# A change to a kernel

A Trainium2 kernel in raw Bass. Each change is traced through the code before it is run; then its result is given, and at the end why.

## The inputs

From the reference program:

~~~python
D_MODEL = 1024
BATCH = 1
SEQ = 512
DEPTH = 2
N_MIXERS = 4
HEAD_DIM = 64
ROPE_THETA = 10000.0
NORM_EPS = 1e-6
PLE_DIM = 256
Q_BLOCK = 128
NEG_INF = -1e30
DIFF_HEADS = D_MODEL // (2 * HEAD_DIM)
DIFF_VDIM = 2 * HEAD_DIM
DIFF_IN = 4 * DIFF_HEADS * HEAD_DIM + DIFF_HEADS * DIFF_VDIM
DIFF_OUT = DIFF_HEADS * DIFF_VDIM
DIFF_LAMBDA_STD = 0.1
NSA_HEADS = D_MODEL // HEAD_DIM
NSA_GROUPS = 4
NSA_CMP_LEN = 32
NSA_CMP_STRIDE = 16
NSA_CMP_HIDDEN = 128
NSA_SLC_BLOCK = 64
NSA_TOPN = 16
NSA_N_LOCAL = 2
NSA_WINDOW = 512
NSA_Q_CHUNK = 16
NSA_FORCE_BONUS = 1e4
NSA_IN = NSA_HEADS * HEAD_DIM + 6 * NSA_GROUPS * HEAD_DIM + 3 * NSA_HEADS
NSA_OUT = NSA_HEADS * HEAD_DIM
MOBA_HEADS = D_MODEL // HEAD_DIM
MOBA_BLOCK = 256
MOBA_TOPK = 3
MOBA_Q_CHUNK = 8
MOBA_IN = 3 * MOBA_HEADS * HEAD_DIM
MOBA_OUT = MOBA_HEADS * HEAD_DIM
DIL_PATTERNS = ((128, 1), (512, 4), (2048, 16))
DIL_HEADS = 8
DIL_Q_BLOCK = 64
DIL_IN = len(DIL_PATTERNS) * 3 * DIL_HEADS * HEAD_DIM
~~~

The reference program's inputs, by name, type and shape:

~~~text
x: float32 [1, 512, 1024]
p: float32 [2, 1, 512, 256]
positions: int32 [1, 512]
norm_gains: float32 [2, 4, 1024]
ple_norm_g: float32 [2, 1024]
ple_gate_w: float32 [2, 1024, 1024]
ple_proj_w: float32 [2, 256, 1024]
ffn_w_up: float32 [2, 1024, 5632]
ffn_conv_w: float32 [2, 3, 5632]
ffn_conv_b: float32 [2, 5632]
ffn_w_down: float32 [2, 2816, 1024]
diff_w_in: float32 [1, 1024, 3072]
diff_w_out: float32 [1, 1024, 1024]
diff_lam_q1: float32 [1, 64]
diff_lam_k1: float32 [1, 64]
diff_lam_q2: float32 [1, 64]
diff_lam_k2: float32 [1, 64]
diff_subln_g: float32 [1, 128]
nsa_w_in: float32 [1, 1024, 2608]
nsa_w_out: float32 [1, 1024, 1024]
nsa_ck_pos: float32 [1, 32, 64]
nsa_ck_w1: float32 [1, 32, 64, 128]
nsa_ck_w2: float32 [1, 128, 64]
nsa_cv_pos: float32 [1, 32, 64]
nsa_cv_w1: float32 [1, 32, 64, 128]
nsa_cv_w2: float32 [1, 128, 64]
moba_w_in: float32 [0, 1024, 3072]
moba_w_out: float32 [0, 1024, 1024]
dil_w_in: float32 [0, 1024, 4608]
dil_w_out: float32 [0, 512, 1024]
~~~

## The kernel

This version passes the check below. Parts that the changes do not touch are left out, as marked.

~~~python
from contextlib import ExitStack, contextmanager
import math
import numpy as np
import concourse.bass as bass
import concourse.mybir as mybir
F32 = mybir.dt.float32
F32R = mybir.dt.float32r
BF16 = mybir.dt.bfloat16
I32 = mybir.dt.int32
ALU = mybir.AluOpType
ACT = mybir.ActivationFunctionType
AX = mybir.AxisListType
P = 128
SEQ = 512
D = 1024
TT = SEQ // P
KT = D // P
HEAD = 64
HALF = D // 2
# ... lines 20 to 24 left out
NEWTON = 3
DIFF_HEADS = D // (2 * HEAD)
LAMBDA_INIT = 0.8 - 0.6 * math.exp(-0.3 * 0)
GROUPS = 4
GHEADS = D // HEAD // GROUPS
# ... lines 30 to 38 left out
RING = 4
RAW = 2
PLAN, _at = {}, 0
for _name, _n in (("v", 8), ("qk", 2 * DIFF_HEADS), ("out0", 8), ("up0", 2 * FT), ("down0", FT),
                  ("gate0a", 4), ("ple0", 2), ("gate0b", 4),
                  ("cmp", GROUPS), ("branch", 1), ("group", 4 * GROUPS), ("out1", 8), ("up1", 2 * FT),
                  ("down1", FT), ("gate1a", 4), ("ple1", 2), ("gate1b", 4)):
    PLAN[_name] = _at
    _at += _n
UNITS = _at
# ... lines 49 to 53 left out
PI_2 = float(np.float32(TWO_PI - PI_1))
PI_3 = float(np.float32(TWO_PI - PI_1 - PI_2))
ROUND = 1.5 * 2.0 ** 23
PI_MAX = float(np.nextafter(np.float32(math.pi), np.float32(0)))
# ... lines 58 to 63 left out
    def link(self, ins):
        self.step(ins)
        self.engine.wait_ge(self.sem, self.base + self.n)
    def wait(self, last):
        self.engine.wait_ge(self.sem, self.base + self.n - last)
    @contextmanager
    def loop(self, start, end, per):
        before = self.base + self.n
        with self.engine.Fori(start, end) as i:
            self.base, self.n = before + per * (i - start), 0
            yield i
            assert self.n == per, (self.n, per)
        self.base, self.n = before + per * (end - start), 0
def trunk(nc, x_in, w_in, const_in, gain_in, conv_in, subln_in, lam_in, pos_in, pT_in, w1_in,
          cpos_in, w2_in, out):
    ctx = ExitStack()
    with ctx:
        def sb(name, shape, dt=F32, on=ctx):
            return on.enter_context(nc.sbuf_tensor(name, shape, dt))
        x = sb("x", [P, TT, D])
        nT_hi = sb("nT_hi", [P, KT, SEQ], F32R)
        nT_lo = sb("nT_lo", [P, KT, SEQ], F32R)
        w_raw = [sb(f"w_raw{i}", [P, D]) for i in range(RAW)]
        w_hi = [sb(f"w_hi{i}", [P, D], F32R) for i in range(RING)]
        w_lo = [sb(f"w_lo{i}", [P, D], F32R) for i in range(RING)]
        cosT = sb("cosT", [P, SEQ])
        sinT = sb("sinT", [P, SEQ])
        g_pre = sb("g_pre", [P, D])
        g_post = sb("g_post", [P, D])
        xn = sb("xn", [P, D])
        ident = sb("ident", [P, P])
        ident_b = sb("ident_b", [P, P], BF16)
        causal_b = sb("causal_b", [P, P], BF16)
        conv = sb("conv", [P, 4 * 2 * FT])
# ... lines 98 to 103 stand in the diff
        subg = sb("subg", [P, 1])
        neg_lam = sb("neg_lam", [P, 1])
        lam = sb("lam", [P, 4])
        junk = sb("junk", [P, D], BF16)
        y0 = sb("y0", [P, TT, HALF])
        nm = sb("nm", [P, TT, 2])
        sums = sb("sums", [P, 2, TT, 2])
        st1 = sb("st1", [P, 4])
        osum = sb("osum", [P, 3, TT])
        coef = sb("coef", [P, 2, TT])
        st2 = sb("st2", [P, 2, TT, 2])
        cst = sb("cst", [P, 3, TT * GHEADS])
        def overlay(*parts):
            with ExitStack() as on:
                return [sb(*part, on=on) for part in parts]
        const, pos_i, ang, turn, xn0, red, lam_v, lam_p = overlay(
            ("const", [P, C_ALL], F32), ("pos_i", [P, SEQ], I32), ("ang", [P, SEQ], F32),
            ("turn", [P, SEQ], F32), ("xn0", [P, TT, D], F32), ("red", [P, SEQ], F32), ("lam_v", [P, 4, HEAD], F32), ("lam_p", [P, 2, HEAD], F32))
        (V, oT0_hi, oT0_lo, qT0, qT1, kT0, kT1, sh, t1, t2, q_sh, q_t1, pr, amix, pT, o_raw, o_nrm, o_sq) = overlay(
            ("V", [P, TT, D], F32), ("oT0_hi", [P, KT, SEQ], F32R), ("oT0_lo", [P, KT, SEQ], F32R),
            ("qT0", [P, SEQ], F32), ("qT1", [P, SEQ], F32), ("kT0", [P, SEQ], F32), ("kT1", [P, SEQ], F32),
            ("sh", [P, SEQ], F32), ("t1", [P, SEQ], F32), ("t2", [P, SEQ], F32),
            ("q_sh", [P, SEQ], F32), ("q_t1", [P, SEQ], F32),
            ("pr", [P, 2, 2, SEQ], F32), ("amix", [P, 2, SEQ], F32), ("pT", [P, 2, SEQ], F32),
            ("o_raw", [P, TT, P], F32), ("o_nrm", [P, TT, P], F32), ("o_sq", [P, TT, P], F32))
        qT, kT = [qT0, qT1], [kT0, kT1]
        hT_hi, hT_lo = overlay(("hT_hi", [P, FT, SEQ], F32R), ("hT_lo", [P, FT, SEQ], F32R))
        pe_raw, pe_hi, pe_lo, sg = overlay(
            ("pe_raw", [P, 2, SEQ], F32), ("pe_hi", [P, 2, SEQ], F32R), ("pe_lo", [P, 2, SEQ], F32R),
            ("sg", [P, TT, HALF], F32))
        keep1 = [("oT1_hi", [P, KT, SEQ], F32R), ("oT1_lo", [P, KT, SEQ], F32R),
                 ("kcmp", [P, GROUPS, N_PAD], F32), ("kc", [P, GROUPS, 2, N_PAD], F32R), ("Vblk", [P, GROUPS, GHEADS * HEAD], F32),
                 ("gates", [P, TT, 3 * D // HEAD], F32)]
        (oT1_hi, oT1_lo, kcmp, kc, Vblk, gates, w1k, w1v, KR, VR, hid_k, hid_v, w2, cbias, gT, ksh, kt1) = overlay(
            *keep1, ("w1k", [P, CMP_LEN // 2, CMP_HIDDEN], F32), ("w1v", [P, CMP_LEN // 2, CMP_HIDDEN], F32),
            ("KR", [P, CMP_STRIDE // 2, GROUPS + 1, N_PAD], F32), ("VR", [P, CMP_STRIDE // 2, GROUPS + 1, N_PAD], F32),
            ("hid_k", [P, GROUPS, N_PAD], F32), ("hid_v", [P, GROUPS, N_PAD], F32),
            ("w2", [P, 2, HEAD], F32), ("cbias", [P, 2], F32), ("gT", [P, SEQ], F32),
            ("ksh", [HEAD, SEQ], F32), ("kt1", [HEAD, SEQ], F32))
        (_, _, _, _, _, _, cm, Vg, vT, Kh, Kl, Q0, Q1, Q2, Q3, gp, gpT, sc, pc, pcT, oc,
         og) = overlay(
            *[("again_" + n, s, d) for n, s, d in keep1],
            ("cm", [P, 2, TT * N_PAD], F32),
            ("Vg", [P, TT, P + HEAD], F32), ("vT", [P, SEQ], F32),
            ("Kh", [P, 2, SEQ], F32R), ("Kl", [P, 2, SEQ], F32R),
            ("Q0", [P, SEQ], F32R), ("Q1", [P, SEQ], F32R), ("Q2", [P, SEQ], F32R), ("Q3", [P, SEQ], F32R),
            ("gp", [P, 2, 2, SEQ], F32), ("gpT", [P, 2, 2, SEQ], F32),
            ("sc", [P, TT, GHEADS, N_PAD], F32), ("pc", [P, TT, GHEADS, N_PAD], F32),
            ("pcT", [P, TT, P], F32), ("oc", [P, TT, GHEADS, HEAD], F32),
            ("og", [P, TT, P], F32))
        Q = [Q0, Q1, Q2, Q3]
        gsh, gt1 = xn[:, 0:SEQ], xn[:, SEQ:2 * SEQ]
        opair = y0
        banks_a = ctx.enter_context(nc.psum_tensor("banks_a", [P, 4, 512], F32))
        banks_b = ctx.enter_context(nc.psum_tensor("banks_b", [P, 4, 512], F32))
        A, B = [banks_a[:, n, :] for n in range(4)], [banks_b[:, n, :] for n in range(4)]
        names = """
# ... lines 161 to 167 stand in the diff
        aff_done gateconv_done conv_done gelu_done h_done hhi_done hlo_done
        ple_in pehi_done pelo_done sig_done xhalf_done
        cmpw_in kr_done shifted_done gsig_done gatesT_done hid_done gelc_done kv_done kvc_done kchi_done kclo_done pad_ready cm_in
        groupkv_done ghi_done glo_done gkx_done vT_done vTt_done vg_done
        csc_done cexp_in cexp_done cp_done cpT_done cpTc_done coc_done oc_done
        gscores_done gnegmax_done gprobs_done gT_done gpTa_done gpTv_done gpv_done
        oread_done opair_done goT_done goThi_done goTlo_done
        out_done chain_act chain_dve chain_pool
        """.split()
        S = {n: ctx.enter_context(nc.semaphore(n)) for n in names}
        block = ctx.enter_context(nc.Block())
        def tok(t):
            return slice(t * P, (t + 1) * P)
        def side(m):
            return slice(m * HEAD, (m + 1) * HEAD)
        def by_token(cols, odd):
            return cols.rearrange("p (n j o) -> p o j n", j=CMP_STRIDE // 2, o=2)[:, odd, :, :]
        def xT_banks(q, t):
            return ((A[0], A[1]), (A[2], A[3]), (B[0], B[1]), (B[2], B[3]))[t] if q == 0 else (B[0], B[1])
        def normed(q, t):
            return xn0[:, t, :] if q == 0 else xn[:, :]
        @block.sync
        def _(sp):
            for t in range(TT):
                sp.dma_start(x[:, t, :], x_in[:, t, :]).then_inc(S[f"x_in{t}"], 16)
                if t < RAW:
                    sp.dma_start(w_raw[t][:, :], w_in[t, :, :]).then_inc(S[f"w_in{t}"], 16)
            with sp.Fori(1, UNITS // RAW) as i:
# ... lines 196 to 199 left out
            for u in range(UNITS // RAW * RAW, UNITS):
                sp.wait_ge(S["w_lo_done"], u + 1 - RAW)
                sp.dma_start(w_raw[u % RAW][:, :], w_in[u, :, :]).then_inc(S[f"w_in{u % RAW}"], 16)
            for t in range(TT):
                sp.wait_ge(S["x_updated"], 4 * (3 * LAYERS - 1) + t + 1)
# ... lines 205 to 207 left out
        def _(pool):
# ... lines 209 to 212 left out
            def low(k, slot, u1):
                pool.wait_ge(S["w_hi_done"], u1)
                pool.tensor_tensor(w_lo[slot][:, :], w_raw[k % RAW][:, :], w_hi[slot][:, :].bitcast(F32),
                                   ALU.subtract).then_inc(S["w_lo_done"], 1)
            def lows(start, end):
                whole = (end - start) // RING
                with pool.Fori(0, whole) as i:
                    for k in range(RING):
                        low(start + k, (start + k) % RING, start + i * RING + (k + 1))
                for u in range(start + whole * RING, end):
                    low(u, u % RING, u + 1)
            def o_normed(h):
                pool.wait_ge(S["ovar_done"], h + 1)
                v, e, y = osum[:, 0, :], osum[:, 1, :], osum[:, 2, :]
                link(pool.tensor_tensor(v, v, coef[:, 0, :], ALU.mult))
                for n in range(NEWTON):
                    link(pool.tensor_tensor(e, y, y, ALU.mult))
                    link(pool.tensor_tensor(e, e, v, ALU.mult))
                    link(pool.tensor_tensor(e, e, coef[:, 1, :], ALU.add))
                    last = pool.tensor_tensor(y, y, e, ALU.mult)
                    if n < NEWTON - 1:
                        link(last)
                last.then_inc(S["orinv_done"], 1)
                pool.wait_ge(S["orinv_done"], h + 1)
                pool.wait_ge(S["oraw_done"], h + 1)
                pool.tensor_tensor(o_nrm[:, :, :], o_raw[:, :, :], y.unsqueeze(2).broadcast_to([P, TT, P]),
                                   ALU.mult).then_inc(S["onrm_done"], 1)
            def query_rope(h, p):
                pool.wait_ge(S["qhalf_done"], h - 1)
                link(pool.tensor_tensor(q_sh[:, :], q_sh[:, :], sinT[:, :], ALU.mult))
                pool.tensor_tensor(qT[p][:, :], q_t1[:, :], q_sh[:, :], ALU.add).then_inc(S["qrope_done"], 1)
            ahead = PLAN["qk"] + RING + 4
            lows(0, ahead)
            with chain.loop(0, (DIFF_HEADS - 2) // 2, 2 * (4 * NEWTON + 1)) as i:
                for p in range(2):
                    u = ahead + 2 * p
                    low(u, u % RING, u + 4 * i + 1)
                    query_rope(2 * i + (p + 2), p)
                    o_normed(2 * i + p)
# ... lines 252 to 258 stand in the diff
            link = chain.link
            def signal(ins, name, value):
                ins.then_inc(S[name], 1)
                act.wait_ge(S[name], value)
            def w_high(u, i=0, per=0):
                if u >= UNITS:
                    return
                if u >= RING:
                    act.wait_ge(S["units_done"], u + 1 - RING + per * i)
                act.wait_ge(S[f"w_in{u % RAW}"], 16 * (u // RAW + 1) + 16 * (per // RAW) * i)
                act.activation(w_hi[u % RING][:, :], w_raw[u % RAW][:, :], ACT.Copy).then_inc(S["w_hi_done"], 1)
            def square(src, accum):
                return act.activation(junk[:, 0:src.shape[-1]], src, ACT.Square, scale=D ** -0.5, accum_out=accum)
            def root(q, t):
                signal(act.activation(std[:, t:t + 1], ss[:, 1, t:t + 1], ACT.Sqrt, bias=ss[:, 0, t:t + 1]), "std_done",
                       4 * q + t + 1)
            def root_table():
                act.activation(std[:, TT:TT + 1], eps[:, :], ACT.Sqrt)
            def first_stats(t):
                link(square(x[:, t, 0:HALF], ss[:, 2, t:t + 1]))
                link(act.activation(ss[:, 0, t:t + 1], ss[:, 2, t:t + 1], ACT.Identity, bias=eps[:, :]))
            def stats(q, t):
                act.wait_ge(S["x_updated"], 4 * (q - 1) + t + 1)
                link(square(x[:, t, HALF:D], ss[:, 1, t:t + 1]))
                root(q, t)
            def input_stats(t):
                act.wait_ge(S[f"x_in{t}"], 16)
                link(square(x[:, t, :], ss[:, 1, t:t + 1]))
                root(0, t)
            def nT_high(q, t):
                for b, bank in enumerate(xT_banks(q, t)):
                    act.wait_ge(S["xT_done"], 8 * q + 2 * t + b + 1)
                    signal(act.activation(nT_hi[:, 4 * b:4 * b + 4, tok(t)],
                                          bank.rearrange("p (k n) -> p k n", k=4), ACT.Copy),
                           "nhi_done", 8 * q + 2 * t + b + 1)
            def gains(q, r):
                if q:
                    act.wait_ge(S["nlo_done"], 8 * q)
                act.dma_start(g_pre[:, :], gain_in[GAINS * (q // 3) + 2 * (q % 3), :, :]).then_inc(S["gain_in"], 16)
                if r is not None:
                    act.dma_start(g_post[:, :], gain_in[GAINS * (r // 2) + 1 + 2 * (r % 2), :, :])\
                        .then_inc(S["gpost_in"], 16)
            def output_norm(r, phase, name, n, q, asked=0):
                U = PLAN[name]
                for k in range(asked, n // 2):
                    w_high(U + k + RING)
                act.wait_ge(S["units_done"], U + n // 2)
                for t in range(TT):
                    signal(square(B[t], yss[:, 0, t:t + 1]), "ysq_done", 4 * r + t + 1)
                    link(act.activation(yst[:, 0, t:t + 1], yss[:, 0, t:t + 1], ACT.Identity, bias=eps[:, :]))
                root_table()
                for k in range(n // 2, n - 4):
                    w_high(U + k + RING)
                def y_stats(t):
# ... lines 313 to 316 left out
                    link(square(A[t], yss[:, 1, t:t + 1]))
                    signal(act.activation(yst[:, 1, t:t + 1], yss[:, 1, t:t + 1], ACT.Sqrt, bias=yst[:, 0, t:t + 1]),
                           "ystd_done", 4 * r + t + 1)
                def x_stats(t):
                    act.wait_ge(S["xfirst_done"], 4 * r + t + 1)
                    first_stats(t)
                    stats(q, t)
# ... lines 324 to 339 left out
            def mlp(layer, name):
                U = PLAN[name]
                def pair(i, p, peeled):
# ... lines 343 to 352 left out
                    w_high(U + RING + 2 * p, i, RING)
# ... lines 354 to 357 left out
                    w_high(U + RING + 2 * p + 1, i, RING)
# ... lines 359 to 364 left out
                    for p in range(2):
                        pair(i, p, False)
            def embed(layer, q, phase):
                Ua, Up, Ub = (PLAN[f"gate{layer}a"], PLAN[f"ple{layer}"], PLAN[f"gate{layer}b"])
                act.wait_ge(S["units_done"], Ua)
                act.dma_start(pe_raw[:, :, :], pT_in[layer, :, :, :]).then_inc(S["ple_in"], 16)
                act.wait_ge(S["ple_in"], 16 * (layer + 1))
                signal(act.activation(pe_hi[:, :, :], pe_raw[:, :, :], ACT.Copy), "pehi_done", layer + 1)
                for k in range(4):
                    w_high(Ua + k + RING)
                def sigmoid(half, t, bank):
                    signal(act.activation(sg[:, t, :], bank[t][:, :], ACT.Sigmoid), "sig_done",
                           8 * layer + 4 * half + t + 1)
                for t in range(TT):
                    sigmoid(0, t, A)
                for k in range(2):
                    w_high(Up + k + RING)
                def second(t):
                    if t < TT - 1:
                        act.wait_ge(S["tile_done"], 3 * phase + t + 1)
                    else:
                        act.wait_ge(S["units_done"], Ub + 4)
                    act.wait_ge(S["xhalf_done"], 4 * layer + t + 1)
                    sigmoid(1, t, B)
                if layer == LAYERS - 1:
                    for t in range(TT):
                        second(t)
                    return
# ... lines 393 to 411 stand in the diff
            act.dma_start(const[:, :], const_in).then_inc(S["consts_in"], 16)
            gains(0, 0)
            act.wait_ge(S["consts_ready"], 2)
            root_table()
            input_stats(0)
            w_high(0)
            input_stats(1)
            nT_high(0, 0)
            w_high(1)
            input_stats(2)
            nT_high(0, 1)
            input_stats(3)
            nT_high(0, 2)
            nT_high(0, 3)
            w_high(2)
            w_high(3)
            act.wait_ge(S["consts_ready"], 5)
            act.dma_start(pos_i[:, :], pos_in).then_inc(S["pos_in"], 16)
            act.dma_start(lam_v[:, :, :], lam_in).then_inc(S["lamv_in"], 16)
            act.dma_start(subg[:, :], subln_in).then_inc(S["sub_in"], 16)
            act.dma_start(conv[:, :], conv_in[0, :, :]).then_inc(S["conv_in"], 16)
            UV = PLAN["v"] + RING
            w_high(UV)
            w_high(UV + 1)
            act.wait_ge(S["rope_in"], 1)
            signal(act.activation(sinT[:, :], red[:, :], ACT.Sin, scale=const[:, C_SIGN:C_SIGN + 1]), "rope_tab", 1)
            act.wait_ge(S["rope_in"], 2)
            signal(act.activation(cosT[:, :], turn[:, :], ACT.Sin), "rope_tab", 2)
# ... lines 440 to 489 left out
            UH = PLAN["qk"] + RING
# ... lines 491 to 494 left out
            with chain.loop(0, (DIFF_HEADS - 4) // 2, 2) as i:
                for p in range(2):
                    head(2 * i + (p + 1), (p + 1) % 2, i=i, per=4, u=UH + 5 + 2 * p)
            for h in range(DIFF_HEADS - 3, DIFF_HEADS):
                head(h, h % 2, keys=h < DIFF_HEADS - 1, queries=h < DIFF_HEADS - 2, u=UH + 3 + 2 * h)
            o_out(DIFF_HEADS - 1)
            w_high(PLAN["out0"] + RING)
            oT_high(DIFF_HEADS - 1)
# ... lines 503 to 514 left out
            for g in range(GROUPS):
                w_high(PLAN["cmp"] + RING + g)
# ... lines 517 to 519 left out
            w_high(PLAN["cmp"] + RING + GROUPS)
            act.wait_ge(S["units_done"], PLAN["branch"] + 1)
# ... lines 522 to 529 left out
            link(act.activation(gates[:, :, :], A[3].rearrange("p (t n) -> p t n", t=TT)[:, :, 0:3 * D // HEAD],
# ... lines 531 to 546 left out
            def group(g, first, i=0, u=0, per=0):
# ... lines 548 to 594 left out
                act.wait_ge(S["units_done"], PLAN["group"] + 4 * g + 4)
# ... lines 596 to 603 left out
                gexps(*seq[1])
                for n, (h, k) in enumerate(seq):
                    gp_turned(h, k)
                    if n + 2 < len(seq):
                        gexps(*seq[n + 2])
                    if n == 1:
                        w_high(u + 3, i, per)
            UG = PLAN["group"] + RING
            group(0, True, u=UG)
            with chain.loop(1, GROUPS, 1) as g:
                group(g, False, i=g, u=UG, per=4)
            w_high(PLAN["out1"] + RING)
            for m in range(2):
                goT_high(2 * GROUPS - 2 + m, m)
            output_norm(2, 3, "out1", 8, 4, asked=1)
            gains(5, 3)
            mlp(1, "up1")
            output_norm(3, 4, "down1", FT, 5)
            embed(1, None, 5)
        @block.vector
        def _(dve):
            chain = Chain(dve, S["chain_dve"])
            link = chain.link
            def signal(ins, name, value):
                ins.then_inc(S[name], 1)
                dve.wait_ge(S[name], value)
            def prepare(q, t):
                if t == 0:
# ... lines 632 to 639 stand in the diff
                                             ALU.mult, ALU.mult).then_inc(S["xn_done"], 1)
            def nT_low(q, t):
                for b, bank in enumerate(xT_banks(q, t)):
                    dve.wait_ge(S["nhi_done"], 8 * q + 2 * t + b + 1)
                    signal(dve.tensor_tensor(nT_lo[:, 4 * b:4 * b + 4, tok(t)],
                                             bank.rearrange("p (k n) -> p k n", k=4),
                                             nT_hi[:, 4 * b:4 * b + 4, tok(t)].bitcast(F32), ALU.subtract),
                           "nlo_done", 8 * q + 2 * t + b + 1)
            def output_norm(r, phase, name, n, q):
                U = PLAN[name]
                dve.wait_ge(S["gpost_in"], 16 * (r + 1))
                for t in range(TT):
                    dve.wait_ge(S["ysq_done"], 4 * r + t + 1)
                    signal(dve.tensor_tensor(y0[:, t, :], B[t], g_post[:, 0:HALF], ALU.mult), "y0_done", 4 * r + t + 1)
                def update(t):
                    dve.wait_ge(S["ystd_done"], 4 * r + t + 1)
                    link(dve.reciprocal(yst[:, 2, t:t + 1], yst[:, 1, t:t + 1]))
                    scale = yst[:, 2, t:t + 1]
                    dve.scalar_tensor_tensor(x[:, t, 0:HALF], y0[:, t, :], scale, x[:, t, 0:HALF], ALU.mult, ALU.add)\
                        .then_inc(S["xfirst_done"], 1)
                    link(dve.scalar_tensor_tensor(A[t], A[t], scale, g_post[:, HALF:D], ALU.mult, ALU.mult))
# ... lines 661 to 675 stand in the diff
                s_, a_, b_ = tmp
                chain.step(dve.tensor_tensor(a_, bank[rows, :], cosT[rows, :], ALU.mult))
                link(dve.stream_shuffle(s_, bank[rows, :], [(n + 16) % 32 for n in range(32)]))
                link(dve.scalar_tensor_tensor(b_, s_, scale, sinT[rows, :], ALU.mult, ALU.mult))
                signal(dve.scalar_tensor_tensor(dst, a_, scale, b_, ALU.mult, ALU.add), name, value)
            def rope_in_bank(bank, name, value, tmp, scale):
                t_, s_ = tmp
                link(dve.scalar_tensor_tensor(t_, bank, scale, sinT[:, :], ALU.mult, ALU.mult))
                chain.step(dve.scalar_tensor_tensor(bank, bank, scale, cosT[:, :], ALU.mult, ALU.mult))
                link(dve.stream_shuffle(s_, t_, [(n + 16) % 32 for n in range(32)]))
                signal(dve.tensor_tensor(bank, bank, s_, ALU.subtract), name, value)
            def mlp(layer, name):
                def pair(i, p):
                    j = 2 * i + p
                    def taps(v, dst, bank):
                        f = j + v * FT
                        dve.wait_ge(S["aff_done"], 2 * FT * layer + 2 * j + v + 1)
                        link(dve.scalar_tensor_tensor(dst[:, 1:SEQ], bank[:, 0:SEQ - 1], conv[:, bass.ds(4 * f + 1, 1)],
                                                      dst[:, 1:SEQ], ALU.mult, ALU.add))
                        last = dve.scalar_tensor_tensor(dst[:, 2:SEQ], bank[:, 0:SEQ - 2], conv[:, bass.ds(4 * f, 1)],
                                                        dst[:, 2:SEQ], ALU.mult, ALU.add)
                        signal(last, ("gateconv_done", "conv_done")[v], FT * layer + j + 1)
                    taps(0, y0[:, p, :], A[2 * p])
                    taps(1, y0[:, 2 + p, :], A[2 * p + 1])
                    dve.wait_ge(S["gelu_done"], FT * layer + j + 1)
                    signal(dve.tensor_tensor(y0[:, 2 + p, :], y0[:, 2 + p, :], y0[:, p, :], ALU.mult), "h_done",
                           FT * layer + j + 1)
                    dve.wait_ge(S["hhi_done"], FT * layer + j + 1)
                    signal(dve.tensor_tensor(hT_lo[:, bass.ds(j, 1), :].rearrange("p a n -> p (a n)"), y0[:, 2 + p, :],
                                             hT_hi[:, bass.ds(j, 1), :].rearrange("p a n -> p (a n)").bitcast(F32),
                                             ALU.subtract), "hlo_done", FT * layer + j + 1)
                dve.wait_ge(S["conv_in"], 16 * (layer + 1))
                with chain.loop(0, FT // 2, 4) as i:
                    for p in range(2):
                        pair(i, p)
            def embed(layer, q, phase):
                Up = PLAN[f"ple{layer}"]
                dve.wait_ge(S["pehi_done"], layer + 1)
                signal(dve.tensor_tensor(pe_lo[:, :, :], pe_raw[:, :, :], pe_hi[:, :, :].bitcast(F32), ALU.subtract),
                       "pelo_done", layer + 1)
                dve.wait_ge(S["units_done"], Up + 1)
                for t in range(TT):
                    dve.wait_ge(S["sig_done"], 8 * layer + t + 1)
                    link(dve.tensor_tensor(sg[:, t, :], sg[:, t, :], B[t][:, :], ALU.mult))
                    signal(dve.tensor_tensor(x[:, t, 0:HALF], x[:, t, 0:HALF], sg[:, t, :], ALU.add), "xhalf_done",
                           4 * layer + t + 1)
                dve.wait_ge(S["units_done"], Up + 2)
                def second(t):
                    dve.wait_ge(S["sig_done"], 8 * layer + 4 + t + 1)
# ... lines 725 to 735 stand in the diff
            dve.tensor_copy(ident[:, :], const[:, C_IDENT:C_IDENT + P]).then_inc(S["consts_ready"], 1)
            dve.tensor_copy(ident_b[:, :], const[:, C_IDENT:C_IDENT + P]).then_inc(S["consts_ready"], 1)
            dve.tensor_copy(causal_b[:, :], const[:, C_CAUSAL:C_CAUSAL + P]).then_inc(S["consts_ready"], 1)
            dve.wait_ge(S["consts_ready"], 5)
            for t in range(TT):
                prepare(0, t)
                if t:
                    nT_low(0, t - 1)
            nT_low(0, 3)
            dve.wait_ge(S["pos_in"], 16)
            link(dve.tensor_copy(ang[:, :], pos_i[:, :]))
            link(dve.tensor_scalar(ang[:, :], ang[:, :], const[:, C_INV:C_INV + 1], None, ALU.mult))
            for n, (r, shift) in enumerate(((red, 0.0), (turn, 0.25))):
                k = cosT
                link(dve.tensor_scalar(k[:, :], ang[:, :], 1.0 / TWO_PI, shift, ALU.mult, ALU.add))
                link(dve.tensor_scalar(k[:, :], k[:, :], ROUND, None, ALU.add))
                link(dve.tensor_scalar(k[:, :], k[:, :], ROUND, None, ALU.subtract))
                link(dve.scalar_tensor_tensor(r[:, :], k[:, :], -PI_1, ang[:, :], ALU.mult, ALU.add))
                link(dve.scalar_tensor_tensor(r[:, :], k[:, :], -PI_2, r[:, :], ALU.mult, ALU.add))
                link(dve.scalar_tensor_tensor(r[:, :], k[:, :], -PI_3, r[:, :], ALU.mult, ALU.add))
                link(dve.tensor_scalar(r[:, :], r[:, :], shift * TWO_PI, None, ALU.add))
                signal(dve.tensor_scalar(r[:, :], r[:, :], PI_MAX, -PI_MAX, ALU.min, ALU.max), "rope_in", n + 1)
            dve.wait_ge(S["lamv_in"], 16)
            dve.wait_ge(S["sub_in"], 16)
            for n in range(2):
                link(dve.tensor_tensor(lam_p[:, n, :], lam_v[:, 2 * n, :], lam_v[:, 2 * n + 1, :], ALU.mult))
            signal(dve.tensor_reduce(lam[:, 0:2], lam_p[:, :, :], AX.X, ALU.add), "lam_sum", 1)
            dve.wait_ge(S["lam_exp"], 1)
            link(dve.tensor_tensor(neg_lam[:, :], lam[:, 3:4], lam[:, 2:3], ALU.subtract))
            link(dve.tensor_scalar(neg_lam[:, :], neg_lam[:, :], -LAMBDA_INIT, None, ALU.add))
            signal(dve.tensor_scalar(subg[:, :], subg[:, :], 1.0 - LAMBDA_INIT, None, ALU.mult), "lam_ready", 1)
            dve.wait_ge(S["rope_tab"], 2)
            for half in range(2):
                dve.wait_ge(S["units_done"], PLAN["v"] + 4 * (half + 1))
                for t in range(TT):
                    signal(dve.tensor_copy(V[:, t, half * HALF:(half + 1) * HALF], (A, B)[half][t][:, :]), "v_done",
# ... lines 772 to 777 left out
            def mix(h, p, qt):
# ... lines 779 to 781 left out
                link(dve.reciprocal(st1[:, 1:2], st1[:, 0:1]))
# ... lines 783 to 786 left out
                signal(dve.scalar_tensor_tensor(amix[:, qt % 2, 0:n], pr[:, qt % 2, 1, 0:n], st1[:, 2:3],
                                                pr[:, qt % 2, 0, 0:n], ALU.mult, ALU.add),
                       "mix_done", 4 * h + qt + 1)
            def o_variance(h, p):
                dve.wait_ge(S["oraw_done"], h + 1)
                chain.step(dve.tensor_reduce(osum[:, 0, :], o_sq[:, :, :], AX.X, ALU.add))
                link(dve.tensor_scalar(osum[:, 1, :], sums[:, p, :, 0], 1e-30, None, ALU.max))
                link(dve.scalar_tensor_tensor(osum[:, 1, :], osum[:, 1, :], EPS, osum[:, 1, :], ALU.mult, ALU.mult))
                link(dve.scalar_tensor_tensor(osum[:, 0, :], osum[:, 0, :], 1.0 / P, osum[:, 1, :], ALU.mult,
                                              ALU.add))
                y = osum[:, 2, :].bitcast(I32)
                link(dve.tensor_scalar(y, osum[:, 0, :].bitcast(I32), 1, None, ALU.arith_shift_right))
                signal(dve.tensor_scalar(y, y, -1.0, float(0x5F3759DF), ALU.mult, ALU.add), "ovar_done", h + 1)
# ... lines 800 to 805 left out
            def query_half(h):
                dve.wait_ge(S["units_done"], PLAN["qk"] + 2 * h + 1)
# ... lines 808 to 810 left out
            def head_rope(h, p, k):
                dve.wait_ge(S["units_done"], PLAN["qk"] + 2 * h + k + 1)
# ... lines 813 to 835 left out
            with chain.loop(0, (DIFF_HEADS - 4) // 2, 2 * (12 + 3 + 1 + 5)) as i:
                for p in range(2):
                    head(2 * i + (p + 1), (p + 1) % 2)
            for h in range(DIFF_HEADS - 3, DIFF_HEADS):
                head(h, h % 2, keys=h < DIFF_HEADS - 1, queries=h < DIFF_HEADS - 2)
            o_variance(DIFF_HEADS - 1, 1)
            oT_low(DIFF_HEADS - 1)
# ... lines 843 to 846 left out
            for g in range(GROUPS):
                dve.wait_ge(S["units_done"], PLAN["cmp"] + g + 1)
# ... lines 849 to 866 left out
            def group(g, first):
                def step(h, k):
                    return 16 * g + 4 * h + k
                U = PLAN["group"]
# ... lines 871 to 880 left out
                def weights_of_branches(h):
                    link(dve.tensor_scalar(st2[:, 0, :, :], sums[:, h % 2, :, :], 1e-30, None, ALU.max))
                    link(dve.reciprocal(st2[:, 1, :, :], st2[:, 0, :, :]))
# ... lines 884 to 892 left out
                def add_branches(h):
                    link(dve.tensor_tensor(og[:, :, 0:HEAD], og[:, :, 0:HEAD], og[:, :, HEAD:P], ALU.add))
                    dst = opair[:, h // 2, :].rearrange("p (t n) -> p t n", t=TT)
                    signal(dve.tensor_tensor(dst[:, :, HEAD * (h % 2):HEAD * (h % 2) + HEAD], og[:, :, 0:HEAD],
                                             oc[:, :, h, :], ALU.add), "opair_done", 4 * g + h + 1)
                for n in range(3):
# ... lines 899 to 909 left out
                    if n == 1 and first:
# ... lines 911 to 914 left out
                        link(dve.tensor_scalar(cm[:, 1, :], cm[:, 0, :], -MASKED, MASKED, ALU.mult, ALU.add))
# ... lines 916 to 920 left out
                for m in range(2):
                    ts_ = slice(2 * m, 2 * m + 2)
                    both = A[m].rearrange("p (t h b n) -> p t h b n", t=2, h=GHEADS, b=2)
                    for b, other in ((1, over_heads(cm[:, 1, :])[:, ts_]), (0, sc[:, ts_, :, :])):
                        link(dve.tensor_tensor(sc[:, ts_, :, :], both[:, :, :, b, :], other, ALU.add))
# ... lines 926 to 934 left out
                link(dve.tensor_reduce(cst[:, 1, :], pc[:, :, :, :].rearrange(flat), AX.X, ALU.add))
                link(dve.tensor_scalar(cst[:, 1, :], cst[:, 1, :], 1e-30, None, ALU.max))
                link(dve.reciprocal(cst[:, 2, :], cst[:, 1, :]))
# ... lines 938 to 976 left out
        def _(pe):
# ... lines 978 to 981 left out
            def transposes(q, t):
                if q and t:
                    pe.wait_ge(S["nlo_done"], 8 * q + 2 * t)
                for b, bank in enumerate(xT_banks(q, t)):
                    pe.wait_ge(S["xn_done"], 8 * q + 2 * t + b + 1)
                    for k in range(4):
                        m = transpose(bank[:, k * P:(k + 1) * P], normed(q, t)[:, (4 * b + k) * P:(4 * b + k + 1) * P])
                    m.then_inc(S["xT_done"], 1)
# ... lines 990 to 999 left out
            def tokens(bank, slot, c, lhs_hi, lhs_lo, kk, t, n_k):
                for pas in range(3):
                    w = (w_hi, w_lo, w_hi)[pas][slot]
                    a = (lhs_hi, lhs_hi, lhs_lo)[pas]
                    m = pe.matmul(bank[:, :], a[:, kk, tok(t)], w[:, c * HALF:(c + 1) * HALF],
# ... lines 1005 to 1012 left out
            def of_tiles(U, n, tiles, banks, lhs_hi, lhs_lo, n_k):
                for c in range(2):
                    kk = 2 * n + c - (n_k if 2 * n >= n_k else 0)
                    for t in tiles:
                        m = tokens(banks[t], (U + n) % RING, c, lhs_hi, lhs_lo, kk, t, n_k)
# ... lines 1018 to 1032 left out
            def cross(U, q, part):
                pe.wait_ge(S["nlo_done"], 8 * q + 4)
# ... lines 1035 to 1044 left out
                pe.wait_ge(S["nlo_done"], 8 * q + 8)
                for n in range(4):
                    part(n, 1).then_inc(S["units_done"], 1)
            def feature_part(U):
                return lambda n, m: features(A[n], (U + n) % RING, nT_hi, nT_lo, cols=slice(256 * m, 256 * m + 256))
# ... lines 1050 to 1060 left out
            def mlp(layer, name, q):
                U = PLAN[name]
                feature_start(U, q)
                with pe.Fori(1, FT // 2) as i:
                    for p in range(2):
                        pe.wait_ge(S["conv_done"], FT * layer + 2 * i + (p - 1))
                        for v in range(2):
                            weights(U + (2 * p + v + 1) + 4 * i)
                            features(A[2 * p + v], (U + 2 * p + v) % RING, nT_hi, nT_lo).then_inc(S["units_done"], 1)
            def down(layer, name, q, r):
                def hidden(n):
                    pe.wait_ge(S["hlo_done"], FT * layer + min(2 * n + 2, FT))
                output(PLAN[name], FT, q, hT_hi, hT_lo, FT, r, hidden)
            def embed(layer, q, after_q):
                Ua, Up, Ub = PLAN[f"gate{layer}a"], PLAN[f"ple{layer}"], PLAN[f"gate{layer}b"]
                cross(Ua, after_q, lambda n, m: of_tiles(Ua, n, (2 * m, 2 * m + 1), A, nT_hi, nT_lo, KT))
                pe.wait_ge(S["pelo_done"], layer + 1)
                for half, banks in enumerate((B, A)):
                    weights(Up + half + 1)
                    for t in range(TT):
                        if half:
                            pe.wait_ge(S["sig_done"], 8 * layer + t + 1)
                        for c in range(2):
                            m = tokens(banks[t], (Up + half) % RING, c, pe_hi, pe_lo, c, t, 2)
# ... lines 1085 to 1094 left out
            for t in range(TT + 1):
                if t < TT:
                    transposes(0, t)
                if t:
                    pe.wait_ge(S["nlo_done"], 2 * t)
                    if t == 1:
                        weights(PLAN["v"] + 2)
                    for n in range(2):
                        m = of_tiles(PLAN["v"], n, (t - 1,), A, nT_hi, nT_lo, KT)
                        if t == TT:
                            m.then_inc(S["units_done"], 1)
            by_unit(PLAN["v"], range(2, 4), A, nT_hi, nT_lo, KT)
            by_unit(PLAN["v"], range(4, 8), B, nT_hi, nT_lo, KT)
            def project(h, part, p):
                k = part // 3
                if part % 3 == 0:
                    pe.wait_ge(S["w_lo_done"], PLAN["qk"] + 2 * h + k + 1)
                    if not (isinstance(h, int) and h == 0):
                        pe.wait_ge(S[("qrope_done", "krope_done")[k]], h)
                m = features(A[k], (PLAN["qk"] + 2 * p + k) % RING, nT_hi, nT_lo, part % 3)
# ... lines 1115 to 1186 left out
            with pe.Fori(0, (DIFF_HEADS - 4) // 2) as i:
                for p in range(2):
                    head(2 * i + (p + 1), (p + 1) % 2)
            for h in range(DIFF_HEADS - 3, DIFF_HEADS):
                head(h, h % 2, keys=h < DIFF_HEADS - 1, queries=h < DIFF_HEADS - 2)
            def last_head(n):
                if n == 2:
                    turn_o(DIFF_HEADS - 1)
                if n == 3:
                    pe.wait_ge(S["oTlo_done"], DIFF_HEADS)
            output(PLAN["out0"], 8, 1, oT0_hi, oT0_lo, KT, 0, last_head)
# ... lines 1198 to 1200 left out
            feature_start(PLAN["cmp"], 3)
            U = PLAN["branch"]
            weights(U + 1)
            features(B[2], U % RING, nT_hi, nT_lo).then_inc(S["units_done"], 1)
# ... lines 1205 to 1231 left out
            def group(g, first):
# ... lines 1233 to 1304 left out
                U = PLAN["group"]
                seq = [(h, k) for h in range(GHEADS) for k in range(TT)]
                for n in range(3):
                    weights(4 * g + (U + n + 1))
                    features(B[n], (U + n) % RING, nT_hi, nT_lo).then_inc(S["units_done"], 1)
# ... lines 1310 to 1320 left out
                for part in range(2):
                    features(A[2], (U + 3) % RING, nT_hi, nT_lo, part)
                gscores(*seq[0])
                features(A[2], (U + 3) % RING, nT_hi, nT_lo, 2).then_inc(S["units_done"], 1)
# ... lines 1325 to 1347 left out
            output(PLAN["out1"], 8, 4, oT1_hi, oT1_lo, KT, 2, last_pairs)
# ... lines 1349 to 1351 left out
def by_features(w):
    k, n = w.shape
    return w.reshape(k // P, P, n // P, P).transpose(2, 1, 0, 3).reshape(n // P, P, D)
def by_tokens(w):
    k = w.shape[0]
    return w.reshape(k // (2 * P), 2, P, 2, HALF).transpose(3, 0, 2, 1, 4).reshape(-1, P, D)
# ... lines 1358 to 1360 left out
def pack(i):
    H = 2 * DIFF_HEADS * HEAD
# ... lines 1363 to 1365 left out
    units.append(np.stack([q, k], 1).reshape(-1, P, D))
    nw = i["nsa_w_in"][0]
    kv = GROUPS * HEAD
    at = D + kv * np.arange(7)
# ... lines 1370 to 1373 left out
    for layer in range(LAYERS):
        if layer == 1:
            units += [by_features(pair("kc", "vc", g)) for g in range(GROUPS)]
            wide = np.zeros((D, P), np.float32)
            wide[:, :3 * D // HEAD] = nw[:, at[6]:]
            units.append(by_features(wide))
            nq = by_features(rotary(nw[:, :D]))
# ... lines 1381 to 1384 left out
        units.append(np.stack([up[:FT], up[FT:]], 1).reshape(-1, P, D))
# ... lines 1386 to 1402 left out
def kernel(**inputs):
# ... lines 1404 to 1407 left out
    gains = np.concatenate([i["norm_gains"], i["ple_norm_g"][:, None]], 1).reshape(LAYERS * GAINS, 1, D)
    taps = np.concatenate([i["ffn_conv_w"], i["ffn_conv_b"][:, None]], 1)
    arrays = {
        "x": i["x"].reshape(TT, P, D).transpose(1, 0, 2),
        "w": pack(i),
        "const": constants(),
        "gains": np.broadcast_to(gains, (LAYERS * GAINS, P, D)),
# ... lines 1415 to 1432 left out
    out = nc.dram_tensor("out", (P, TT, D), F32, kind="ExternalOutput").ap()
    trunk(nc, *args, out)
    got = run(nc, [feeds], core_ids=[0]).results[0]["out"]
    return got.transpose(1, 0, 2).reshape(1, SEQ, D)
~~~

## The check

Each version is built for the chip and then run in the instruction-level simulator with its race detector on. The run must end, and the outputs must be finite and agree with the reference within bounds. A version can fail by a data race, a semaphore race, a deadlock, NaN or inf, wrong values, a read of memory that it has not written, or a refusal by the build. The simulator fills memory that was never written with NaN and refuses most reads of bytes that still belong to an earlier tile. The race detector takes semaphore waits and drains, with what follows from them, as order. Queue order serves between TensorE's matmuls and transposes, except in the row-tile case below; on another engine it does not order a compute instruction's write after an earlier compute instruction's read, whatever the distance. It also counts as data races, when nothing orders them, two engines on one PSUM bank and 32-partition quadrant, reads included; two matmuls from different row tiles of one tiling mode into one bank and quadrant; and two Pool instructions in which different Q7 cores both read or both write the same 16 partitions, the cores being counted from each operand's start partition. A wait on an engine's compute instruction covers its earlier compute instructions. Most reads of SBUF or PSUM bytes last written under another tensor's name are refused, padding included.

## Change 1, to the kernel above

~~~diff
--- before.py
+++ after.py
@@ -98,6 +98,7 @@
         eps = sb("eps", [P, 1])
         ss = sb("ss", [P, 3, TT])
         std = sb("std", [P, TT + 1])
+        newton = sb("newton", [P, 3, TT])
         rinv = sb("rinv", [P, TT])
         yss = sb("yss", [P, 2, TT])
         yst = sb("yst", [P, 3, TT])
@@ -161,7 +162,7 @@
         x_in0 x_in1 x_in2 x_in3 consts_in gain_in gpost_in conv_in lamv_in pos_in sub_in
         w_in0 w_in1 w_hi_done w_lo_done units_done tile_done
         consts_ready rope_in rope_tab lam_sum lam_exp lam_ready
-        std_done xn_done xT_done nhi_done nlo_done x_updated
+        std_done xn_done ss_done guess_done rinv_done xT_done nhi_done nlo_done x_updated
         ysq_done y0_done ystd_done xfirst_done v_done
         qhalf_done qrope_done krope_done scores_done negmax_done probs_done mix_done mixT_done ovar_done orinv_done pT_done pv_done
         oraw_done onrm_done oT_done oThi_done oTlo_done
@@ -252,7 +253,26 @@
                     low(u + 1, (u + 1) % RING, u + 4 * i + 2)
             o_normed(DIFF_HEADS - 2)
             o_normed(DIFF_HEADS - 1)
-            lows(ahead + 2 * (DIFF_HEADS - 2), UNITS)
+            U = PLAN["cmp"]
+            lows(ahead + 2 * (DIFF_HEADS - 2), U)
+            def inverse_root(t):
+                pool.wait_ge(S["guess_done"], t + 1)
+                v, y, e = newton[:, 0, t:t + 1], newton[:, 1, t:t + 1], newton[:, 2, t:t + 1]
+                link(pool.tensor_scalar(v, v, -0.5, None, ALU.mult))
+                for n in range(NEWTON):
+                    link(pool.tensor_tensor(e, y, y, ALU.mult))
+                    link(pool.tensor_scalar(e, e, v, 1.5, ALU.mult, ALU.add))
+                    if n < NEWTON - 1:
+                        link(pool.tensor_tensor(y, y, e, ALU.mult))
+                pool.tensor_tensor(rinv[:, t:t + 1], y, e, ALU.mult).then_inc(S["rinv_done"], 1)
+            inverse_root(0)
+            inverse_root(1)
+            low(U, U % RING, U + 1)
+            inverse_root(2)
+            low(U + 1, (U + 1) % RING, U + 2)
+            low(U + 2, (U + 2) % RING, U + 3)
+            inverse_root(3)
+            lows(U + 3, UNITS)
         @block.scalar
         def _(act):
             chain = Chain(act, S["chain_act"])
@@ -393,19 +413,22 @@
                 for t in range(TT):
                     act.wait_ge(S["xhalf_done"], 4 * layer + t + 1)
                     first_stats(t)
+                def last_stats(t):
+                    act.wait_ge(S["x_updated"], 4 * (q - 1) + t + 1)
+                    signal(square(x[:, t, HALF:D], ss[:, 1, t:t + 1]), "ss_done", t + 1)
                 second(0)
-                stats(q, 0)
+                last_stats(0)
                 second(1)
                 nT_high(q, 0)
-                stats(q, 1)
+                last_stats(1)
                 second(2)
                 w_high(Ub + 4)
                 nT_high(q, 1)
-                stats(q, 2)
+                last_stats(2)
                 w_high(Ub + 5)
                 second(3)
                 w_high(Ub + 6)
-                stats(q, 3)
+                last_stats(3)
                 nT_high(q, 2)
                 w_high(Ub + 7)
                 nT_high(q, 3)
@@ -632,8 +655,11 @@
                     dve.wait_ge(S["gain_in"], 16 * (q + 1))
                 elif q:
                     dve.wait_ge(S["xT_done"], 8 * q + 2 * t)
-                dve.wait_ge(S["std_done"], 4 * q + t + 1)
-                link(dve.reciprocal(rinv[:, t:t + 1], std[:, t:t + 1]))
+                if q == 3:
+                    dve.wait_ge(S["rinv_done"], t + 1)
+                else:
+                    dve.wait_ge(S["std_done"], 4 * q + t + 1)
+                    link(dve.reciprocal(rinv[:, t:t + 1], std[:, t:t + 1]))
                 for half in range(2):
                     cols = slice(HALF * half, HALF * half + HALF)
                     dve.scalar_tensor_tensor(normed(q, t)[:, cols], x[:, t, cols], rinv[:, t:t + 1], g_pre[:, cols],
@@ -661,15 +687,14 @@
                     signal(dve.tensor_tensor(x[:, t, HALF:D], x[:, t, HALF:D], A[t], ALU.add), "x_updated",
                            4 * phase + t + 1)
                 turns(q, update)
-            def turns(q, update):
-                update(0)
-                prepare(q, 0)
-                for t in range(1, TT - 1):
+            def turns(q, update, guess=None):
+                for t in range(TT):
                     update(t)
-                    nT_low(q, t - 1)
+                    if guess:
+                        guess(t)
+                    if 0 < t < TT - 1:
+                        nT_low(q, t - 1)
                     prepare(q, t)
-                update(TT - 1)
-                prepare(q, TT - 1)
                 nT_low(q, TT - 2)
                 nT_low(q, TT - 1)
             def rope(bank, dst, name, value, rows=slice(0, P), tmp=None, scale=1.0):
@@ -725,11 +750,17 @@
                     link(dve.tensor_tensor(A[t], sg[:, t, :], A[t], ALU.mult))
                     signal(dve.tensor_tensor(x[:, t, HALF:D], x[:, t, HALF:D], A[t], ALU.add), "x_updated",
                            4 * phase + t + 1)
+                def guess(t):
+                    dve.wait_ge(S["ss_done"], t + 1)
+                    link(dve.tensor_tensor(newton[:, 0, t:t + 1], ss[:, 1, t:t + 1], ss[:, 0, t:t + 1], ALU.add))
+                    y = newton[:, 1, t:t + 1].bitcast(I32)
+                    link(dve.tensor_scalar(y, newton[:, 0, t:t + 1].bitcast(I32), 1, None, ALU.arith_shift_right))
+                    signal(dve.tensor_scalar(y, y, -1.0, float(0x5F3759DF), ALU.mult, ALU.add), "guess_done", t + 1)
                 if layer == LAYERS - 1:
                     for t in range(TT):
                         second(t)
                     return
-                turns(q, second)
+                turns(q, second, guess)
             dve.memset(eps[:, :], EPS).then_inc(S["consts_ready"], 1)
             dve.memset(ss[:, 0, :], EPS).then_inc(S["consts_ready"], 1)
             dve.wait_ge(S["consts_in"], 16)
~~~

### Trace

1. Hunks in the diff's order.
 - `newton`: a new [P, 3, TT] F32 SBUF tensor, 48 bytes per partition.
 - `names`: adds `ss_done`, `guess_done`, `rinv_done`.
 - Pool: the tail `lows(..., UNITS)` is cut at `U = PLAN["cmp"]`. Four `inverse_root` calls are interleaved with `low(U)`, `low(U+1)`, `low(U+2)`, then `lows(U + 3, UNITS)`.
 - Scalar `embed`: `stats(q, t)` becomes `last_stats(t)`, which signals `ss_done` in place of `std_done`.
 - Vector `prepare`: for q == 3 it waits on `rinv_done` and skips the reciprocal.
 - Vector `turns`: one loop with an optional `guess`.
 - Vector `embed`: `guess(t)` writes `newton` rows 0 and 1 and signals `guess_done`.

2. `newton`: 48 bytes per partition is small growth, and the total cannot be formed from the printed lines. Who writes before the first read? `guess` writes row 0 with `link(dve.tensor_tensor(newton[:, 0, t:t + 1], ...))`, then row 1 through an I32 bitcast. Row 2, `e`, is first written by `tensor_tensor(e, y, y)`. All three are written under the name `newton`. Closed.

3. Pool arithmetic, t = 0. `v` becomes -0.5·v. Each round gives e = y², then e = e·v + 1.5, then y = y·e. With NEWTON = 3, rounds 0 and 1 update y, and round 2 leaves the product to the final write of `rinv`. That is three full Newton steps for 1/sqrt(v). The input is `ss[:, 1] + ss[:, 0]`, where `first_stats` has already added eps to row 0; the old root took the same sum. The constant 0x5F3759DF in fp32 is rounded, which shifts the guess by a few tens of ulp, and three steps absorb that. Every dependent pair is separated by `link`, which waits on the chain semaphore. All operands are SBUF and start at partition 0, so each Q7 core stays on its own 16 partitions. The values are right.

4. Can Pool's write of `rinv` overtake earlier Vector reads of `rinv` for q = 2? Pool waits `guess_done >= t + 1`, incremented by a Vector instruction issued after those reads, and a wait covers that engine's earlier instructions. Vector's read for q = 3 waits `rinv_done >= t + 1`, incremented by the writer itself. Vector's reciprocal for q = 4 rewrites `rinv` on the engine that read it. Its order rests on the many completed signals in between, for example the `nT_low` ones. No race appears here.

5. `ss` handoff: Scalar signals `ss_done` on the square and waits for t + 1. Row 0 was written earlier by a linked Identity on the same engine. `guess` waits `ss_done >= t + 1`. Layer 1's embed returns before any `last_stats`, so the values 1 to 4 are used once each. Closed.

6. Can the interleaving lock up within q = 3? `PLAN["cmp"]` equals Ub + 4.
 - Scalar's order is second(0), last_stats(0), second(1), nT_high(3,0), last_stats(1), second(2), w_high(cmp), nT_high(3,1), last_stats(2), w_high(cmp+1), second(3), w_high(cmp+2), last_stats(3).
 - Pool's order is root 0, root 1, low(cmp), root 2, low(cmp+1), low(cmp+2), root 3.
 - nT_high(3,0) needs root 0, which needs last_stats(0); both come earlier.
 - low(cmp) needs w_high(cmp), which precedes last_stats(2).
 - nT_high(3,1) needs root 1, which Pool runs before low(cmp).
 - w_high(cmp+1) needs raw slot data, for which sync waits `w_lo_done >= cmp`; those are the low parts through cmp - 1, done before root 0.
 - w_high(cmp+2) needs low(cmp), done before root 2.
 - Root 3 needs last_stats(3), which follows w_high(cmp+2); low(cmp+2) can then complete.
 No cycle is visible in these lines.

7. `turns` by hand, TT = 4. t = 0: update, prepare. t = 1: update, nT_low(0), prepare. t = 2: update, nT_low(1), prepare. t = 3: update, prepare. Then nT_low(2) and nT_low(3). For callers without `guess` this is the old order exactly. With it, guess(1) precedes nT_low(0) and waits on last_stats(1). That sits behind nT_high(3,0), which needs only prepare(3,0) and its transposes. Closed.

8. The removed calls: which counts went with `stats`? `stats` ended in `root(q, t)`, which does `signal(..., "std_done", 4 * q + t + 1)`. `signal` increments once and then runs `act.wait_ge(S[name], value)`. The thresholds are absolute and assume four increments for every earlier q.
 - q = 0, by `input_stats`: 1 to 4.
 - q = 1 and q = 2 come from the layer 0 output norms through `x_stats` and end at 12.
 - q = 3: `last_stats` gives none, so `std_done` stays at 12.

9. Does a later phase still use `std_done`? `output_norm(2, 3, "out1", 8, 4, asked=1)` on Scalar has q = 4. Its `x_stats(0)` runs `stats(4, 0)` and so `root(4, 0)`: the increment makes 13 and Scalar waits for 4·4 + 0 + 1 = 17. Could another instruction add the missing four? In the printed code only `root` raises `std_done`, and the diff changes neither its formula nor the threshold in `prepare`. The next root, which would give 14, sits behind this same wait on Scalar.

10. The other side of the same count: Vector's `prepare(4, 0)` takes the else branch and waits `std_done >= 17`. It stops at 13 as well. TensorE then lacks `xn_done` for q = 4 and its transposes stall; Pool and sync stall in turn on `w_hi_done` and `w_lo_done`. The kernel cannot reach the second MLP or the output DMAs.

11. Weighing. The new arithmetic, the bytes handed between Vector, Pool and Scalar, and the Pool interleaving all close. The lost four increments of `std_done` are certain on every schedule: the semaphore reaches 13 while Scalar and Vector both require 17 in the layer 1 output norm after `out1`. Nothing earlier in the printed lines fails. The forecast is a hang at that wait.

Verdict before the run: it deadlocks (chance of passing: 3 in 100).

### Result

The version deadlocked.

~~~text
DeadlockException: Deadlock detected!
simulate(): machine quiescent with 48 timeline(s) still parked — deadlock:
  core 0 I-10852: parked on SemWait { wait: SyncWait { sync_type: semaphore, id: 114, ant_name: Some("w_lo_done"), wait_mode: sem_ge_reg, wait_value: None, wait_reg: Some("SP_tmp_63") }, receive_overhead_ns: 0 }
  core 0 I-2512: parked on SemWait { wait: SyncWait { sync_type: semaphore, id: 123, ant_name: Some("std_done"), wait_mode: sem_ge_imm, wait_value: Some(17), wait_reg: None }, receive_overhead_ns: 4 }
  core 0 I-463: parked on SemWait { wait: SyncWait { sync_type: semaphore, id: 113, ant_name: Some("w_hi_done"), wait_mode: sem_ge_reg, wait_value: None, wait_reg: Some("Pool_tmp_460") }, receive_overhead_ns: 35 }
  core 0 I-5097: parked on SemWait { wait: SyncWait { sync_type: semaphore, id: 123, ant_name: Some("std_done"), wait_mode: sem_ge_imm, wait_value: Some(17), wait_reg: None }, receive_overhead_ns: 7 }
[cut]
~~~

## Trying a fix

Steps 8 to 10 found it: the two parked waits for `std_done` at 17 are Scalar's `root(4, 0)` and Vector's `prepare(4, 0)`, four increments short. Signalling `last_stats` on `std_done` restores 13 to 16 and leaves every absolute threshold unchanged; `guess` must wait there too.

~~~diff
--- before.py
+++ after.py
@@ -163,5 +163,5 @@
         w_in0 w_in1 w_hi_done w_lo_done units_done tile_done
         consts_ready rope_in rope_tab lam_sum lam_exp lam_ready
-        std_done xn_done ss_done guess_done rinv_done xT_done nhi_done nlo_done x_updated
+        std_done xn_done guess_done rinv_done xT_done nhi_done nlo_done x_updated
         ysq_done y0_done ystd_done xfirst_done v_done
         qhalf_done qrope_done krope_done scores_done negmax_done probs_done mix_done mixT_done ovar_done orinv_done pT_done pv_done
@@ -416,5 +416,5 @@
                 def last_stats(t):
                     act.wait_ge(S["x_updated"], 4 * (q - 1) + t + 1)
-                    signal(square(x[:, t, HALF:D], ss[:, 1, t:t + 1]), "ss_done", t + 1)
+                    signal(square(x[:, t, HALF:D], ss[:, 1, t:t + 1]), "std_done", 4 * q + t + 1)
                 second(0)
                 last_stats(0)
@@ -752,5 +752,5 @@
                            4 * phase + t + 1)
                 def guess(t):
-                    dve.wait_ge(S["ss_done"], t + 1)
+                    dve.wait_ge(S["std_done"], 4 * q + t + 1)
                     link(dve.tensor_tensor(newton[:, 0, t:t + 1], ss[:, 1, t:t + 1], ss[:, 0, t:t + 1], ALU.add))
                     y = newton[:, 1, t:t + 1].bitcast(I32)
~~~

With q = 3, `last_stats` raises `std_done` to 13 through 16, and `guess` waits for those same values; `root(4, 0)` then makes 17. The square carries the increment, so the handoff of `ss` stays ordered, and `first_stats` for q = 4 follows `xfirst_done`, after the reads in `guess`. The remaining risk is a fault in the later phases that the hang hid, or a refused operand form; neither shows in the printed lines, so a pass is likely. Chance of passing: 90 in 100.

The patched version passed the check.

The run confirms that `std_done` reaches its counts once `last_stats` raises it, and that no second fault was hidden in the simulator; the patched version was not run on a chip. The patch cures the fault: no wait is added, and nothing of the change is given up, since `ss_done` only merges into `std_done`. That the parked waits belong to `root` and `prepare` is computed, as the message names no engine. The three hunks were tested only together.

## Why change 1 failed

The deciding rule comes from the code: a threshold computed as `4 * q + t + 1` is reachable only if every earlier q has made its four increments. Before the change, `stats(q, t)` in layer 0's `embed` made them through `root`. A chip would hang too, since the Trainium skill's page on debugging hangs names unsatisfiable semaphore waits as a cause; that is not run.

The trace in hindsight. The forecast was right. Steps 8 and 9 decided it, and the threshold they computed is the one the result shows. Step 8's assignment of q = 1 and q = 2 to the layer 0 output norms rests on calls in left-out lines, though the threshold formula fits that count. The count of 13 is computed, not printed in the message. The patched version, which leaves the Newton arithmetic, the `turns` loop and the Pool interleaving as they are, bears out steps 3, 6 and 7 in the simulator. For step 5 it settles less: the `ss` handoff now runs over `std_done`, with the same instruction signalling. The trace named no second fault, and none showed.

To carry over. When a change moves one phase off a semaphore whose waits use absolute counts computed from a phase index, count the increments that vanish and check every later wait on that semaphore, on each engine that uses it.
